# A change to a kernel

A Trainium2 kernel in Tile. Each change is traced through the code before it is run; then its result is given, and at the end why.

## The inputs

From the reference program:

~~~python
D_MODEL = 2048
BATCH = 1
SEQ = 256
DEPTH = 1
DEC_BATCH = 8
DEC_SEQ = 1
PAST_LEN = 2048
PAGE_SIZE = 128
A_CHUNK = 128
A_GROUP_DIM = 128
A_GROUPS = D_MODEL // A_GROUP_DIM
D_A = A_GROUPS * A_GROUP_DIM
B_HEADS = 16
B_HEAD_DIM = 128
D_B = B_HEADS * B_HEAD_DIM
CONV_W = 4
DELTA_CHUNK = 64
D_FF = 4 * D_MODEL
D_IN = 2 * D_A + 4 * D_B + 2 * B_HEADS + 2 * D_MODEL
ALPHA = (2.0 * DEPTH) ** 0.25
BETA_INIT = (8.0 * DEPTH) ** -0.25
LN_EPS = 1e-5
RMS_EPS = 1e-6
kernel_name = "hybrid_gmlp_gated_deltanet_deepnorm_step"
_first_inputs = setup_inputs
_narrow_inputs = setup_inputs
~~~

The reference program's inputs, by name, type and shape:

~~~text
x_prompt: float32 [1, 256, 2048]
x_sample: float32 [8, 1, 2048]
state_conv: float32 [1, 8, 3, 6144]
state_ssm: float32 [1, 8, 16, 128, 128]
w_in: float32 [1, 2048, 16416]
w_s: float32 [1, 16, 128, 128]
b_s: float32 [1, 16, 128]
ln_v_g: float32 [1, 2048]
ln_v_b: float32 [1, 2048]
w_conv: float32 [1, 4, 6144]
a_log: float32 [1, 16]
dt_bias: float32 [1, 16]
w_onorm: float32 [1, 128]
w_proj_a: float32 [1, 2048, 2048]
w_proj_b: float32 [1, 2048, 2048]
w_o: float32 [1, 2048, 2048]
ln1_g: float32 [1, 2048]
ln1_b: float32 [1, 2048]
w_up: float32 [1, 2048, 8192]
w_down: float32 [1, 8192, 2048]
ln2_g: float32 [1, 2048]
ln2_b: float32 [1, 2048]
~~~

## The kernel

This version passes the check below. Parts that the changes do not touch are left out, as marked.

~~~python
from contextlib import ExitStack
import concourse.bass as bass
import concourse.tile as tile
from concourse import mybir
from concourse._compat import with_exitstack
F32 = mybir.dt.float32
F32R = mybir.dt.float32r
AF = mybir.ActivationFunctionType
ALU = mybir.AluOpType
PSUM = bass.MemoryType.PSUM
DRAM = bass.MemoryType.DRAM
P = 128
DM = 2048
KT = 16
TP = 256
TS = 8
T = TP + TS
H = 16
HG = 4
NG = 4
ALPHA = 2.0 ** 0.25
LN_EPS = 1e-5
RMS_EPS = 1e-6
FF_Q = 4
ORDER = "g0 g1 va g2 ga g3 gb u z pa pb wo"
FS_STEP = 1300.0
NUP = 15
NPE = 5
NPOOL = 3
ONV = (5, 10, 14, 15)
START = (("w", 0, 4), ("x", 0, 4), ("w", 4, 8), ("x", 4, 8), ("x", 8, 12), ("b", 1), ("x", 12, 16), ("b", 2), ("b", 3))
LANES = "fdnms"
QB = 5
DB = 6
PSM = 2
PSA = 5
SB = 4
SK = 4
SMB = 4
CVB = 2
RAW = 4
LEAD = 4
BIGB = 6
EB = 8
A_TABLE = 1300.0
V_AHEAD = 3600.0
A_AHEAD = 3000.0
SLACK = 300.0
DMA_LAG = 1700.0
C_CONV = 0
C_LVG = 192
C_LVB = 208
C_L1G = 224
C_L1B = 240
C_L2G = 256
C_L2B = 272
C_ON = 288
NCOL = 289
def stream_plan():
    plan = [("ba", 0)]
    def group(g):
        return [(s, 4 * g + j) for s in ("q", "k", "v") for j in range(HG)]
    for part in ORDER.split():
        kind, _, cut = part.partition(":")
        if kind[0] == "g" and kind[1].isdigit():
            plan += group(int(kind[1]))
        else:
            lo, hi = (int(c) for c in cut.split("-")) if cut else (0, 16)
            plan += [(kind, m) for m in range(lo, hi)]
    for qq in range(FF_Q):
        plan += [("up" if 16 * qq + m >= NUP else "up0", 16 * qq + m) for m in range(16)]
        plan += [("dn%d" % qq, m) for m in range(16)]
    return plan
@with_exitstack
def hybrid_step(ctx: ExitStack, tc: tile.TileContext, I, O):
    nc = tc.nc
    V, S, G_, PE = nc.vector, nc.scalar, nc.gpsimd, nc.tensor
    plan = stream_plan()
    NB = len(plan)
    NH = 2 * NB
    const = ctx.enter_context(tc.tile_pool(name="const", bufs=1))
    bigp = ctx.enter_context(tc.tile_pool(name="big", bufs=BIGB))
    rawp = ctx.enter_context(tc.tile_pool(name="raw", bufs=RAW))
    whp = ctx.enter_context(tc.tile_pool(name="whp", bufs=LEAD + 1))
    wlp = ctx.enter_context(tc.tile_pool(name="wlp", bufs=LEAD))
    ep = ctx.enter_context(tc.tile_pool(name="e", bufs=EB))
    smp = ctx.enter_context(tc.tile_pool(name="sm", bufs=SMB))
    cvp = ctx.enter_context(tc.tile_pool(name="cv", bufs=CVB))
    psm = ctx.enter_context(tc.tile_pool(name="psm", bufs=PSM, space=PSUM))
    psa = ctx.enter_context(tc.tile_pool(name="psa", bufs=PSA, space=PSUM))
    pss = ctx.enter_context(tc.tile_pool(name="pss", bufs=1, space=PSUM))
    pools = {}
    early = ctx.enter_context(ExitStack())
    pools["d"] = early.enter_context(tc.tile_pool(name="dq", bufs=DB))
    pools["q"] = early.enter_context(tc.tile_pool(name="q", bufs=QB))
    pools["s"] = early.enter_context(tc.tile_pool(name="sp", bufs=2))
    dram = ctx.enter_context(tc.tile_pool(name="dram", bufs=1, space=DRAM))
    uid = [0]
    def nm(s):
        uid[0] += 1
        return "%s_%d" % (s, uid[0])
    def big(name, shape=(P, KT, T), dt=F32):
        return bigp.tile(list(shape), dt, tag="big", name=nm(name))
    def qt(name, shape, dt=F32):
        return pools["q"].tile(list(shape), dt, tag="q", name=nm(name))
    def dt_(name, shape):
        return pools["d"].tile(list(shape), F32, tag="d", name=nm(name))
    def spt(name, shape, dt=F32):
        return pools["s"].tile(list(shape), dt, tag=name, name=nm(name))
    def sm(name, shape, dt=F32):
        return smp.tile(list(shape), dt, tag="sm", name=nm(name))
    def et(name, shape=(P, T), dt=F32):
        return ep.tile(list(shape), dt, tag="e", name=nm(name))
    banks = [0]
    def axf(n=1):
        banks[0] -= n
    def ax(shape):
        banks[0] += 1
        return psa.tile(list(shape), F32, tag="ax", name=nm("ax"))
    def st_tile():
        return pss.tile([P, T], F32, tag="st", name=nm("st"))
    clk = {"p": 0.0, "v": 0.0, "a": 0.0, "y": 0.0, "g": 0.0, "d": 0.0}
    rdy = {}
    cur = [{"t": 0.0}]
    def free(ap):
        n = 1
        for x in ap.shape[1:]:
            n *= x
        return n
    def est(e, cost, out, ins, after=0.0):
        t = max(clk[e], after)
        for x in ins:
            if not isinstance(x, float):
                t = max(t, rdy.get(x.tensor.name, 0.0))
        clk[e] = t + cost
        f = clk[e] + 60.0
        rdy[out.tensor.name] = f
        cur[0]["t"] = max(cur[0]["t"], f)
    def dma(q, out, in_, track=True, after=0.0, ready=None, key=None):
        t = max(clk[q], after, rdy.get(in_.tensor.name, 0.0) if ready is None else ready)
        clk[q] = t + (1050.0 if q == "g" else 60.0)
        n = max(out.shape[0] * free(out), in_.shape[0] * free(in_))
        clk["d"] = max(clk["d"], t + 1300.0) + 4.0 * n / 360.0
        f = clk["d"] + (700.0 if out.tensor.name.startswith("raw") else DMA_LAG)
        rdy[key or out.tensor.name] = f
        if track and not out.tensor.name.startswith("out_"):
            cur[0]["t"] = max(cur[0]["t"], f)
        (G_ if q == "g" else nc.sync).dma_start(out=out, in_=in_)
    table = [None]
    TABLED = (AF.Silu, AF.Gelu, AF.Exp, AF.Sqrt, AF.Sigmoid)
    def act_cost(out, func, plain):
        c = 95 + 0.85 * free(out) + (0 if plain else 140)
        if func in TABLED and func != table[0]:
            table[0] = func
            c += A_TABLE
        return c
    def act(out, in_, func, scale=1.0, bias=None, after=0.0):
        plain = isinstance(scale, float) and bias is None
        est("a", act_cost(out, func, plain), out, [in_], after)
        if bias is None:
            S.activation(out=out, in_=in_, func=func, scale=scale)
        else:
            S.activation(out=out, in_=in_, func=func, scale=scale, bias=bias)
    def act_sum(out, in_, func, total):
        est("a", act_cost(out, func, True) + 60.0, out, [in_])
        rdy[total.tensor.name] = rdy[out.tensor.name]
        S.activation(out=out, in_=in_, func=func, accum_out=total)
    def scp(out, in_):
        est("a", act_cost(out, AF.Copy, True), out, [in_])
        S.copy(out=out, in_=in_)
    def vcp(out, in_):
        est("v", 70 + 0.52 * free(out), out, [in_])
        V.tensor_copy(out=out, in_=in_)
    def tt(out, a, b, op, after=0.0):
        est("v", 70 + 1.04 * free(out), out, [a, b], after)
        V.tensor_tensor(out=out, in0=a, in1=b, op=op)
    def ts(out, a, s1, s2, op0, op1=None):
        est("v", 70 + 1.04 * free(out), out, [a])
        if op1 is None:
            V.tensor_scalar(out=out, in0=a, scalar1=s1, scalar2=None, op0=op0)
        else:
            V.tensor_scalar(out=out, in0=a, scalar1=s1, scalar2=s2, op0=op0, op1=op1)
    def stt(out, a, s, b, op0, op1):
        est("v", 130 + 1.04 * free(out), out, [a, b])
        V.scalar_tensor_tensor(out=out, in0=a, scalar=s, in1=b, op0=op0, op1=op1)
    def recip(out, in_):
        est("v", 6.5 * free(out), out, [in_])
        V.reciprocal(out=out, in_=in_)
    def mm(out, lhsT, rhs, start, stop):
        n = free(rhs)
        est("p", max(n * (1.67 if rhs.dtype == F32 else 0.42), 214 if rhs.dtype == F32 else 107), out, [lhsT, rhs])
        PE.matmul(out=out, lhsT=lhsT, rhs=rhs, start=start, stop=stop)
    def tr(out, in_, idt):
        est("p", 109, out, [in_])
        PE.transpose(out, in_, idt)
    def bc_mid(ap, n):
        p, t = ap.shape
        return ap.unsqueeze(1).to_broadcast([p, n, t])
    def rsqrt(out, a, shape, scale=1.0):
        for _ in rsqrt_steps(out, a, shape, scale):
            pass
# ... lines 202 to 215 left out
    cst = const.tile([P, P], F32, name="cst")
    ident = cst
    cols = const.tile([P, NCOL], F32, name="cols")
    ones = const.tile([P, P], F32, name="ones")
    selz = const.tile([P, 255], F32R, name="selz")
    sc8 = const.tile([8, 1], F32, name="sc8")
    rows2 = const.tile([48, 2], F32, name="rows2")
    COL = const.tile([P, 2, 48], F32, name="COL")
    EGC = const.tile([P, 2, H], F32, name="EGC")
    NEG = const.tile([P, 2, H], F32, name="NEG")
    NP = const.tile([P, 6, P], F32, name="NP")
    TI = const.tile([P, 4, P], F32, name="TI")
    KDC = const.tile([P, 2, H], F32, name="KDC")
    EGL = const.tile([P, 2, H], F32, name="EGL")
    QKV = const.tile([P, 3, H, TS], F32, name="QKV")
    QKP = const.tile([P, 3, P], F32, name="QKP")
    ACC = const.tile([P, 2, P], F32, name="ACC")
    ebt = const.tile([P, 6], F32, name="ebt")
    VS = QKV[:, 2]
    MSV = const.tile([P, KT, TS], F32, name="MSV")
    w00 = const.tile([P, H], F32, name="w00")
    bs0 = const.tile([P, H], F32, name="bs0")
    wcv = cols[:, 0:192].rearrange("p (s h t) -> p s h t", s=3, h=16)
    def col(base, m):
        return cols[:, base + m:base + m + 1]
    d_gc = dram.tile([H, T], F32, name="d_gc")
    d_eg = dram.tile([H, T], F32, name="d_eg")
    d_bt = dram.tile([H, T], F32, name="d_bt")
    d_r = dram.tile([NG, 8, T], F32, name="d_r")
    d_n = dram.tile([NG, 2, 4, HG, 32, 32], F32, name="d_n")
    d_t = dram.tile([NG, 2, 4, HG, 8, 4, 32], F32, name="d_t")
    d_p = dram.tile([NG, 2, P, HG, P], F32, name="d_p")
    d_es = dram.tile([2, H * TS], F32, name="d_es")
    d_o = dram.tile([H, P, TP], F32, name="d_o")
    d_ya = dram.tile([KT, P, T], F32, name="d_ya")
    d_sga = dram.tile([KT, P, T], F32, name="d_sga")
    d_sg = dram.tile([KT, P, T], F32, name="d_sg")
    d_z = dram.tile([KT, P, T], F32, name="d_z")
    d_mac = dram.tile([KT, P, T], F32, name="d_mac")
    raw, whi, wlo = {}, {}, {}
    def dma_w(j):
        if j >= NH:
            return
        b, h = divmod(j, 2)
        raw[j] = rawp.tile([P, 8, P], F32, tag="raw", name="raw%d" % j)
        dma("y", out=raw[j], in_=I["wt"][b, :, 8 * h:8 * h + 8, :], after=lo_end.get(j - RAW, 0.0))
    def hi_w(j):
        if j >= NH:
            return
        whi[j] = whp.tile([P, 8, P], F32R, tag="hi", name="hi%d" % j)
        act(whi[j], raw[j], AF.Copy, after=pe_end.get(j - LEAD - 1, 0.0))
    def lo_w(j):
        if j >= NH:
            return
        wlo[j] = wlp.tile([P, 8, P], F32R, tag="lo", name="lo%d" % j)
        tt(wlo[j], raw.pop(j), whi[j].bitcast(F32), ALU.subtract, after=pe_end.get(j - LEAD, 0.0))
        lo_end[j] = clk["v"]
    rhs = {}
    ps_of = {}
    pe_end, lo_end = {}, {}
    def mms(j):
        b, h = divmod(j, 2)
        kind = plan[b][0]
        xh, xl = rhs[kind]
        if h == 0:
            ps_of[b] = psm.tile([P, T + 2], F32, tag="mm", name="mm%d" % b)
        ps = ps_of[b][:, 0:xh.shape[2]]
        hi, lo = whi.pop(j), wlo.pop(j)
        est("p", 24 * 113.0, ps, [hi, lo])
        pe_end[j] = clk["p"]
        for kk in range(8):
            k = 8 * h + kk
            PE.matmul(out=ps, lhsT=hi[:, kk, :], rhs=xh[:, k, :], start=(k == 0), stop=False)
            PE.matmul(out=ps, lhsT=hi[:, kk, :], rhs=xl[:, k, :], start=False, stop=False)
            PE.matmul(out=ps, lhsT=lo[:, kk, :], rhs=xh[:, k, :], start=False, stop=(k == 15))
    lanes = {k: [] for k in LANES}
    done = set()
    slot = [0]
    evacs = []
    main = cur[0]
    def advance(lane):
        while lane:
            name, gen, st = lane[0]
            cur[0] = st
            try:
                st["need"] = next(gen)
                cur[0] = main
                return st["need"]
            except StopIteration:
                cur[0] = main
                lane.pop(0)
                done.add(name)
    def free_now():
        return clk["v"] <= clk["p"] + V_AHEAD and clk["a"] <= clk["p"] + A_AHEAD
    def has_banks(lane, keep):
        need = lane[0][2]["need"]
        return not isinstance(need, int) or banks[0] + need <= PSA - keep
    def step(keep):
        for lane in lanes.values():
            n = 0
            while lane and n < 8 and free_now() and lane[0][2]["t"] <= clk["p"] - SLACK and has_banks(lane, keep):
                n += 1
                if advance(lane) == "wait":
                    break
    def require(name):
        while name not in done:
            own = [ln for ln in lanes.values() if any(c[0] == name for c in ln)]
            if own and has_banks(own[0], 0) and advance(own[0]) != "wait":
                continue
            if not any(lanes.values()):
                raise RuntimeError("no chain " + name)
            for lane in lanes.values():
                if lane and lane not in own and has_banks(lane, 0):
                    advance(lane)
    def run_evacs():
        for gen in list(evacs):
            if next(gen, done) is done:
                evacs.remove(gen)
    def queue(lane, name, gen):
        lanes[lane].append((name, gen, {"t": 0.0, "need": 0}))
    def wait_for(*names):
        while not all(n in done for n in names):
            yield "wait"
    ten = {}
    def split2(hi, lo, src):
        act(hi, src, AF.Copy)
        tt(lo, src, hi.bitcast(F32), ALU.subtract)
    def ba_chain(ps):
        RW = qt("RW", (48, T))
        V.memset(RW[0:32, :], 0.0)
        act(RW[0:16, :], ps[0:16, :], AF.Sigmoid)
        sl = slice(32, 48)
        nx = qt("nx", (48, T))
        dt = rows2[sl, 1:2]
        rl = qt("rl", (48, T))
        act(rl[sl, :], ps[sl, :], AF.Relu, bias=dt)
        act(nx[sl, :], ps[sl, :], AF.Abs, bias=dt)
        dma("g", out=d_bt, in_=RW[0:16, :])
        yield
        z = qt("z", (48, T))
        ea = rows2[sl, 0:1]
        act(z[sl, :], nx[sl, :], AF.Exp, scale=-1.0)
        act(ea, ea, AF.Exp)
        t = qt("t", (48, T))
# ... lines 360 to 377 left out
        yield
        V.tensor_tensor_scan(out=RW[sl, :], data0=t[sl, :], data1=rl[sl, :], initial=0.0, op0=ALU.mult, op1=ALU.add)
        act(z[sl, :], RW[sl, :], AF.Exp)
        dma("g", out=d_gc, in_=RW[sl, :])
        dma("g", out=d_eg, in_=z[sl, :])
        yield 1
        pc = ax([P, 2, 48])
        for c in range(2):
            tr(pc[:, c, :], RW[0:48, c * P:(c + 1) * P], ident[0:48, 0:48])
        for i, src in enumerate((z[sl, TP:T], RW[0:16, TP:T])):
            dma("g", out=d_es[i].rearrange("(h b) -> h b", b=TS), in_=src)
        yield
        for i in range(2):
# ... lines 391 to 441 left out
        def flush():
            for ps, c, i in pend:
                act(ten["vtok"][i][:, c], ps, AF.Copy)
                axf()
            pend.clear()
# ... lines 447 to 470 left out
    def flat(G, b0, shape):
        v = G[:, b0:b0 + 4, :].rearrange("p a t -> p (a t)")[:, 0:1024]
        return v.rearrange("p (c h d) -> p c h d", c=2, h=HG)
    def vsam(G):
        v = G[:, 8:12, :].rearrange("p a t -> p (a t)")[:, 1024:1056]
        return v.rearrange("p (h b) -> p h b", h=HG)
    def norm_chain(g):
        G = ten["G%d" % g]
        h0 = HG * g
        hs = slice(h0, h0 + HG)
        X = G[:, 12:16, :]
# ... lines 482 to 488 left out
        def wv(t):
            return wcv[:, :, hs, t].unsqueeze(3).to_broadcast([P, 3, HG, TS])
# ... lines 491 to 502 left out
        for i in range(6):
# ... lines 504 to 522 left out
            yield
        a = et("a", (8, T))
        ts(a, st[0:8, :], RMS_EPS, None, ALU.add)
        r = et("r", (8, T))
        yield from rsqrt_steps(r, a, (8, T), scale=sc8)
        dma("g", out=d_r[g], in_=r)
        yield
# ... lines 530 to 535 left out
        dma("y", out=X, in_=d_r[g, 0:4, :].partition_broadcast(P))
        scp(out=QKV[:, 1, hs, :], in_=G[:, 4:8, TP:T])
        yield
        yield
        tt(G[:, 0:4, :], G[:, 0:4, :], X, ALU.mult)
        yield
        scp(out=QKV[:, 0, hs, :], in_=G[:, 0:4, TP:T])
        scp(out=QKV[:, 2, hs, :], in_=vsam(G))
        yield
    def delta_chain(g):
        yield from wait_for("ba", "n%d" % g)
        G = ten["G%d" % g]
        h0 = HG * g
        hs = slice(h0, h0 + HG)
        R, kd = flat(G, 8, 4), flat(G, 12, 4)
        qd = G[:, 4:8, 0:P]
        nd, tdd = d_n[g], d_t[g]
        yield 2
        D = [dt_("D", (P, HG, P)) for _ in range(2)]
        for c in range(2):
            dma("y", out=D[c], in_=d_gc[hs, c * P:(c + 1) * P].partition_broadcast(P))
        bN = sm("bN", (P, 32))
        for kq in range(4):
            dma("y", out=bN[32 * kq:32 * kq + 32, :],
                in_=d_bt[hs, 0:TP].rearrange("h (x i) -> x h i", i=32))
        pv = [ax([P, 4, P]) for _ in range(2)]
        for c in range(2):
            for a in range(4):
                tr(pv[c][:, a, :], R[:, c, a, :], ident)
        yield
        for c in range(2):
# ... lines 567 to 570 left out
            yield
        for c in range(2):
            act(D[c], D[c], AF.Exp)
            G_.affine_select(out=D[c], in_=D[c], pattern=[[0, HG], [1, P]], base=0, channel_multiplier=-1,
                             compare_op=ALU.is_ge, fill=0.0)
        Pm = []
        def diag_out(c):
            for a in range(4):
                s_ = slice(32 * a, 32 * a + 32)
                dma("y", out=nd[c, a].rearrange("h j i -> j h i"), in_=Pm[c][s_, :, s_])
        for c in range(2):
            yield 2
            pp, pa = ax([P, HG, P]), ax([P, HG, P])
            for h in range(HG):
                kc = G[:, 4 + h, c * P:(c + 1) * P]
                mm(out=pp[:, h, :], lhsT=kc, rhs=kc, start=True, stop=True)
                mm(out=pa[:, h, :], lhsT=kc, rhs=G[:, h, c * P:(c + 1) * P], start=True, stop=True)
            yield
            pm = dt_("P", (P, HG, P))
            tt(pm, pp, D[c], ALU.mult)
            tt(D[c], pa, D[c], ALU.mult)
            axf(2)
            Pm.append(pm)
        yield 2
        pk = [ax([P, HG, P]) for _ in range(2)]
        for c in range(2):
            for h in range(HG):
                tr(pk[c][:, h, :], G[:, 4 + h, c * P:(c + 1) * P], ident)
        for c in range(2):
            diag_out(c)
            dma("y", out=d_p[g, c], in_=Pm[c])
        Pm = None
        yield
        for h in range(HG):
            act(kd[:, 0, h, :], pk[0][:, h, :], AF.Copy, scale=KDC[:, 0, h0 + h:h0 + h + 1])
        axf()
        yield
        for h in range(HG):
            act(kd[:, 1, h, :], pk[1][:, h, :], AF.Copy, scale=KDC[:, 1, h0 + h:h0 + h + 1])
        axf()
        dma("y", out=qd, in_=d_eg[hs, P:2 * P].partition_broadcast(P))
        yield
        N = [dt_("N", (P, 16, 32)) for _ in range(2)]
        ndf = nd.rearrange("c a h j i -> (c a h) j i")
        for s in range(2):
            for kq in range(4):
                dma("y", out=N[s][32 * kq:32 * kq + 32], in_=ndf[:, 16 * s:16 * s + 16, :])
        yield
        tt(qd, G[:, 0:4, P:2 * P], qd, ALU.mult)
        yield
        Tt = G[:, 0, 0:256].rearrange("p (k i) -> p k i", i=32)
        dma("y", out=Tt, in_=I["eye"])
        yield
        yield
        tt(Tt, Tt, bc_mid(bN, 8), ALU.mult)
        for s in range(2):
            tt(N[s], N[s], bc_mid(bN, 16), ALU.mult)
        yield
        cost = 0.0
        tmp = None
        for j in range(31):
            n, m = 31 - j, j // 4 + 1
            if tmp is None:
                tmp = et("tmp", (P, 256))
            tv = tmp[:, 0:n * m].rearrange("p (m n) -> p m n", n=n)
            src = N[j // 16][:, j % 16, j + 1:32]
            tt(tv, bc_mid(src, m), Tt[:, 0:m, j].unsqueeze(2).to_broadcast([P, m, n]), ALU.mult)
            tt(Tt[:, 0:m, j + 1:32], Tt[:, 0:m, j + 1:32], tv, ALU.subtract)
            cost += 2 * (130 + 1.05 * n * m)
            if cost > FS_STEP and j < 30:
                cost, tmp = 0.0, None
                yield
        yield
        for kq in range(4):
            dma("y", out=tdd.rearrange("c a h k q i -> (c a h) k q i")[:, :, kq, :], in_=Tt[32 * kq:32 * kq + 32])
        N = tmp = bN = None
        yield
        yield
        if g:
            yield from wait_for("f%d" % (g - 1))
        load_blocks(g, 0)
        yield
        yield
        queue("f", "f%d" % g, final_chain(g, D))
    def pair(b, a):
        return (0, 3, 5)[b] + a - b - 1
    def load_blocks(g, c):
        for h in range(HG):
            sh = slice(32 * h, 32 * h + 32)
            dma("y", out=TI[sh, :, sh], in_=d_t[g][c, :, h].rearrange("a k q i -> (k q) a i"))
        for b in range(3):
            for h in range(HG):
                sh = slice(32 * h, 32 * h + 32)
                o = pair(b, b + 1)
                dma("y", out=NP[sh, o:o + 3 - b, sh],
                    in_=d_p[g, c, 32 * b:32 * b + 32, h, 32 * b + 32:P].rearrange("j (a i) -> j a i", i=32))
    def solve(Rc, vn):
        for a in range(4):
            if a:
                yield 1
                ps = ax([P, P])
                for b in range(a):
                    mm(out=ps, lhsT=NP[:, pair(b, a), :], rhs=Rc[:, b, :], start=(b == 0), stop=(b == a - 1))
                yield
                tt(Rc[:, a, :], Rc[:, a, :], ps, ALU.subtract)
                axf()
            yield 1
            pt = ax([P, P])
            mm(out=pt, lhsT=TI[:, a, :], rhs=Rc[:, a, :], start=True, stop=True)
            yield
            act(Rc[:, a, :], pt, AF.Copy)
            axf()
            yield
            at = rdy[Rc.tensor.name]
            for h in range(HG):
                dma("y", out=vn[32 * a:32 * a + 32, h], in_=Rc[32 * h:32 * h + 32, a, :], ready=at, key="vn",
                    track=(a == 3))
    def final_chain(g, Am):
        G = ten.pop("G%d" % g)
        h0 = HG * g
        hs = slice(h0, h0 + HG)
        R, kd = flat(G, 8, 4), flat(G, 12, 4)
        sv = flat(G, 0, 4)
        s1, vn = sv[:, 0], sv[:, 1]
        qd = G[:, 4:8, 0:P]
        ks = G[:, 4:8, P:2 * P]
        yield from solve(R[:, 0], vn)
        load_blocks(g, 1)
        yield
        yield 2
        ps1, po = ax([P, HG, P]), ax([P, HG, P])
        for h in range(HG):
            mm(out=ps1[:, h, :], lhsT=kd[:, 0, h, :], rhs=vn[:, h, :], start=True, stop=True)
        for h in range(HG):
            mm(out=po[:, h, :], lhsT=Am[0][:, h, :], rhs=vn[:, h, :], start=True, stop=True)
        yield
        act(s1, ps1, AF.Copy)
# ... lines 708 to 711 left out
        for h in range(HG):
            mm(out=pks[:, h, :], lhsT=G[:, 4 + h, P:2 * P], rhs=s1[:, h, :], start=True, stop=True)
        yield
        for h in range(HG):
            act(ks[:, h, :], pks[:, h, :], AF.Copy, scale=NEG[:, 1, h0 + h:h0 + h + 1])
        axf()
        yield
        at = rdy[G.tensor.name]
        for a in range(4):
            for h in range(HG):
                dma("y", out=vn[32 * h:32 * h + 32, a], in_=ks[32 * a:32 * a + 32, h], ready=at)
        yield
        yield
        tt(R[:, 1], R[:, 1], vn, ALU.add)
        yield from solve(R[:, 1], vn)
        yield
        yield 2
        po, ps2 = ax([P, HG, P]), ax([P, HG, P])
        for h in range(HG):
            mm(out=po[:, h, :], lhsT=qd[:, h, :], rhs=s1[:, h, :], start=True, stop=False)
            mm(out=po[:, h, :], lhsT=Am[1][:, h, :], rhs=vn[:, h, :], start=False, stop=True)
        for h in range(HG):
            mm(out=ps2[:, h, :], lhsT=kd[:, 1, h, :], rhs=vn[:, h, :], start=True, stop=True)
        yield
        act(R[:, 1], po, AF.Copy)
        for h in range(HG):
            stt(s1[:, h, :], s1[:, h, :], EGL[:, 1, h0 + h:h0 + h + 1], ps2[:, h, :], ALU.mult, ALU.add)
        axf(2)
        dma("g", out=O["ssm_p"][hs].rearrange("h k v -> k h v"), in_=s1)
        yield
        ss = et("ss", (P, 2, HG))
        for c in range(2):
            for h in range(HG):
                act_sum(kd[:, c, h, :], R[:, c, h, :], AF.Square, ss[:, c, h:h + 1])
            yield
        a = et("oa", (P, 2, HG))
        ts(a, ss, 1.0 / P, RMS_EPS, ALU.mult, ALU.add)
        r = et("or", (P, 2, HG))
        yield from rsqrt_steps(r, a, (P, 2, HG))
        yield
        for c in range(2):
            tt(R[:, c], R[:, c], r[:, c].unsqueeze(2).to_broadcast([P, HG, P]), ALU.mult)
        yield 2
        pt = [ax([P, HG, P]) for _ in range(2)]
# ... lines 756 to 764 left out
    def load_state(i, pool, bufs):
        t = pool.tile([P, SK, P], F32, tag="s", bufs=bufs, name=nm("Ss"))
        dma("y", out=t, in_=I["ssm"][:, SK * i:SK * i + SK, :], track=False)
        return t
    def sample_chain():
        yield from wait_for("ba", "n0", "n1", "n2", "n3")
        st = {i: load_state(i, pools["s"], SB) for i in range(SB)}
        NT = P // SK
# ... lines 773 to 795 left out
        e, be, ne, kq, ss, rr = (ebt[:, i:i + 1] for i in range(6))
# ... lines 797 to 819 left out
    def ya_chain():
        yield from wait_for("f2")
        hi, lo = big("yah", dt=F32R), big("yal", dt=F32R)
        t = {}
# ... lines 824 to 834 left out
    def yb_chain():
        yield from wait_for("f3", "samp", "ya")
        hi, lo = big("ybh", dt=F32R), big("ybl", dt=F32R)
        t = {}
# ... lines 839 to 858 left out
        for _ in range(3):
# ... lines 860 to 872 left out
    def ft(name, shape):
        return pools["f"].tile(list(shape), F32, tag="l", bufs=7, name=nm(name))
    ln = {}
    def ln_begin(r):
        st = st_tile()
        mm(out=st, lhsT=ones, rhs=r[:, 0, :], start=True, stop=True)
        c = ft("lc", (P, T))
        act(c, st, AF.Copy, scale=1.0 / P)
        ln["c"] = c
        ln["s1"] = ft("ls1", (P, T))
        ln["s2"] = ft("ls2", (P, T))
    def ln_sub(r, m):
        tt(r[:, m, :], r[:, m, :], ln["c"], ALU.subtract)
    def ln_sq(r, m):
        if m == 0:
            act(ln["s2"], r[:, 0, :], AF.Square)
            return None
        sq = et("lsq", (P, T))
        act(sq, r[:, m, :], AF.Square)
        return sq
    def ln_acc(r, m, sq):
        if m == 0:
            vcp(out=ln["s1"], in_=r[:, 0, :])
        else:
            tt(ln["s1"], ln["s1"], r[:, m, :], ALU.add)
            tt(ln["s2"], ln["s2"], sq, ALU.add)
# ... lines 899 to 913 left out
        rsqrt(rs, a, (P, T), scale=sign)
        ln.clear()
        return md, rs
    def evac_ba(b, m, ps):
        pb = qt("pb", (48, T))
        act(pb, ps[0:48, :], AF.Copy)
        queue("n", "ba", ba_chain(pb))
        yield
# ... lines 922 to 934 left out
    def evac_qkv(b, kind, m, ps):
# ... lines 936 to 938 left out
        if jj == 0:
# ... lines 940 to 944 left out
            ten["tail%d" % g] = cvp.tile([P, 3, HG, 11], F32, tag="tail", name="tail%d" % g)
        G = ten["G%d" % g]
        tail = ten["tail%d" % g]
        cv = et("cv", (P, 3 + T))
        G_.memset(cv[:, 0:3], 0.0)
        cb = 4 * (16 * s + m)
        act(cv[:, 3:3 + T], ps, AF.Copy)
        ac = et("ac", (P, TP))
        act(ac, ps[:, 0:TP], AF.Copy, scale=col(cb, 3))
        yield
        for t in (2, 1, 0):
            stt(ac, cv[:, t:t + TP], col(cb, t), ac, ALU.mult, ALU.add)
        G_.tensor_copy(out=tail[:, s, j, :], in_=cv[:, 3 + TP - 3:3 + T])
        yield
        if s == 2:
            vp = G[:, 8:12, :].rearrange("p a t -> p (a t)")[:, 0:1024].rearrange("p (x h i) -> p x h i", h=HG, i=32)
            act(vp[:, :, j, :], ac.rearrange("p (x i) -> p x i", i=32), AF.Silu)
        else:
            act(G[:, jj, 0:TP], ac, AF.Silu)
        if jj == 11:
            queue("n", "n%d" % g, norm_chain(g))
            queue("d", "d%d" % g, delta_chain(g))
    def evac_u(b, m, ps):
        gu = et("gu")
        act(gu, ps, AF.Gelu)
        pm = ax([P, 2, P])
        for c in range(2):
            mm(out=pm[:, c, :], lhsT=ten["vtok"][m // 4][:, c, m % 4, :], rhs=ten["ws"][m // 2][0][:, m % 2, :], start=True, stop=True)
        bsv = ten["ws"].pop(m // 2)[1][:, 1, :] if m % 2 else ten["ws"][m // 2][1][:, 0, :]
        yield
        mx = et("mx", (P, 2, P))
        tt(mx, pm, bc_mid(bsv, 2), ALU.add)
        axf()
        tt(gu[:, 0:TP], mx.rearrange("p c t -> p (c t)"), gu[:, 0:TP], ALU.mult)
        tt(gu[:, TP:T], MSV[:, m, :], gu[:, TP:T], ALU.mult)
        dma("g", out=d_ya[m], in_=gu)
        if m == 15:
            ten.pop("vtok")
            queue("s", "ya", ya_chain())
    def load_ws(i):
        w = et("ws", (P, 2, P))
        dma("y", out=w, in_=I["wst"][:, 2 * i:2 * i + 2, :])
        G_.affine_select(out=w, in_=w, pattern=[[0, 2], [1, P]], base=0, channel_multiplier=-1,
                         compare_op=ALU.is_ge, fill=0.0)
        bs = et("bs", (P, 2, P))
        dma("y", out=bs, in_=I["b_s"][2 * i:2 * i + 2, :].partition_broadcast(P))
        ten.setdefault("ws", {})[i] = (w, bs)
    def evac_gate(b, kind, m, ps):
        sg = et("sg")
        act(sg, ps, AF.Sigmoid)
        dma("g", out=(d_sga if kind == "ga" else d_sg)[m], in_=sg)
        yield
    def evac_pa(b, m, ps):
        t = ten["mc"].pop(m)[0]
        tt(t, ps, t, ALU.mult)
        dma("g", out=d_mac[m], in_=t)
        yield
    def evac_z(b, m, ps):
        sz = et("sz")
        act(sz, ps, AF.Silu)
        dma("g", out=d_z[m], in_=sz)
        if m == 15:
            queue("s", "yb", yb_chain())
        yield
    def load_mc(kind, m):
        t = [et("mc")]
        if kind == "pa":
            dma("y", out=t[0], in_=d_sga[m])
        else:
            dma("y", out=t[0], in_=d_mac[m])
            t.append(et("sgb"))
            dma("y", out=t[1], in_=d_sg[m])
        ten.setdefault("mc", {})[m] = t
    def evac_pb(b, m, ps):
        if m == 0:
            rhs["wo"] = (big("mh", dt=F32R), big("ml", dt=F32R))
        t, sg = ten["mc"].pop(m)
        tt(sg, ps, sg, ALU.mult)
        tt(t, t, sg, ALU.add)
        hi, lo = rhs["wo"]
        act(hi[:, m, :], t, AF.Copy)
        yield
        tt(lo[:, m, :], t, hi[:, m, :].bitcast(F32), ALU.subtract)
    def evac_wo(b, m, ps):
        if m == 0:
            early.close()
            pools["f"] = ctx.enter_context(tc.tile_pool(name="ff", bufs=1))
# ... lines 1032 to 1075 left out
    def x1_chain():
# ... lines 1077 to 1079 left out
        x1l = pools["f"].tile([P, KT, T], F32R, tag="x1l", name="x1l")
# ... lines 1081 to 1144 left out
    def ln_tail(r):
# ... lines 1146 to 1150 left out
        p2 = psm.tile([P, T + 2], F32, tag="mm", name="mmln")[:, 0:T]
# ... lines 1152 to 1165 left out
        def sub(eng):
            lo, hi = subs.pop(0) if eng is V else subs.pop()
            eng.tensor_tensor(out=r[:, lo:hi, :], in0=r[:, lo:hi, :], in1=bc_mid(md, hi - lo), op=ALU.add)
        for _ in range(NPOOL):
# ... lines 1170 to 1194 left out
    def evac(b):
        kind, m = plan[b]
        ps = ps_of.pop(b)
        if kind != "up0":
            ps = ps[:, 0:T]
        if kind == "ba":
            return evac_ba(b, m, ps)
        elif kind == "va":
            return evac_va(b, m, ps)
        elif kind in "qkv":
            return evac_qkv(b, kind, m, ps)
        elif kind == "u":
            return evac_u(b, m, ps)
        elif kind in ("ga", "gb"):
            return evac_gate(b, kind, m, ps)
        elif kind == "pa":
            return evac_pa(b, m, ps)
        elif kind == "pb":
            return evac_pb(b, m, ps)
        elif kind == "z":
            return evac_z(b, m, ps)
        elif kind == "wo":
            return evac_wo(b, m, ps)
        elif kind in ("up", "up0"):
            return evac_up(b, m, ps)
        else:
            return evac_dn(b, int(kind[2:]), m, ps)
    with tc.manual_schedule():
# ... lines 1223 to 1226 left out
        raw[0] = rawp.tile([P, 8, P], F32, tag="raw", name="raw0")
        for part in START:
            if part[0] == "w":
                sl = slice(*part[1:])
                dma("y", out=raw[0][:, sl, :], in_=I["wt"][0, :, sl, :])
            elif part[0] == "x":
                sl = slice(*part[1:])
                dma("y", out=xs[:, sl, :], in_=I["xt"][:, sl, :])
            else:
                dma_w(part[1])
        dma("y", out=cst, in_=I["cst"])
        dma("y", out=rows2, in_=I["rows2"])
        dma("y", out=cols, in_=I["cols"])
        dma("g", out=w00, in_=I["w00"].partition_broadcast(P))
        dma("g", out=bs0, in_=I["bs0"].partition_broadcast(P))
        G_.memset(ones, 1.0)
        G_.memset(selz.bitcast(F32), 0.0)
        G_.memset(selz.bitcast(F32)[:, 127:128], 1.0)
        G_.memset(NP, 0.0)
        G_.memset(TI, 0.0)
        G_.memset(sc8, 1.0)
        G_.memset(sc8[0:4, :], float(P) ** -0.5)
        whi[0] = whp.tile([P, 8, P], F32R, tag="hi", name="hi0")
        wlo[0] = wlp.tile([P, 8, P], F32R, tag="lo", name="lo0")
        for part in START:
            if part[0] == "w":
                sl = slice(*part[1:])
                split2(whi[0][:, sl, :], wlo[0][:, sl, :], raw[0][:, sl, :])
                if part[2] == 8:
                    raw.pop(0)
                    dma_w(RAW)
            elif part[0] == "x":
                for k in range(part[1], part[2], 2):
                    split2(xh[:, k:k + 2, :], xl[:, k:k + 2, :], xs[:, k:k + 2, :])
            elif part[1] < LEAD:
                hi_w(part[1])
                if part[1] < LEAD - 1:
                    lo_w(part[1])
                    dma_w(part[1] + RAW)
        xs = None
        for j in range(NH):
            slot[0] = j
            b, h = divmod(j, 2)
            kind, m = plan[b]
            if j == 40:
                dma("g", out=O["conv_keep"], in_=I["conv_keep"])
            if h == 0 and b + 2 < NB and plan[b + 2] == ("u", 0):
                load_ws(0)
            if h == 0:
# ... lines 1276 to 1281 left out
                    if m == 0:
                        require("ya" if kind == "pa" else "yb")
                    load_mc(kind, m)
                elif kind == "up" and m == NUP:
                    require("x1")
            mms(j)
            step(1 if any(k == "u" for k, _ in plan[b:b + 4]) else 0)
            hi_w(j + LEAD)
            lo_w(j + LEAD - 1)
            dma_w(j + LEAD - 1 + RAW)
            run_evacs()
            if h == 1:
                gen = evac(b)
                if next(gen, done) is not done:
                    evacs.append(gen)
        while evacs:
            run_evacs()
_OUT_SHAPES = {
    "y": (P, KT, T),
    "tails": (P, 3, H, 11),
    "ssm_p": (H, P, P),
    "v_s": (P, KT, TS),
# ... lines 1304 to 1306 left out
def arrange(inputs):
    import numpy as np
    f = {k: np.asarray(v) for k, v in inputs.items()}
    f32 = np.float32
    w_in = f["w_in"][0]
    plan = stream_plan()
    wt = np.zeros((len(plan), P, KT, P), f32)
    def put(b, w):
        wt[b] = w.reshape(KT, P, -1).transpose(1, 0, 2)
    cut = {"u": 0, "va": 2048, "q": 4096, "k": 6144, "v": 8192, "z": 10240, "ga": 12320, "gb": 14368}
    for b, (kind, m) in enumerate(plan):
        if kind == "ba":
            wt[b, :, :, 0:16] = w_in[:, 12288:12304].reshape(KT, P, 16).transpose(1, 0, 2)
            wt[b, :, :, 32:48] = w_in[:, 12304:12320].reshape(KT, P, 16).transpose(1, 0, 2)
        elif kind in cut:
            c = cut[kind] + P * m
# ... lines 1323 to 1326 left out
        else:
            qq = int(kind[2:])
            put(b, f["w_down"][0][DM * qq:DM * (qq + 1), P * m:P * m + P])
    x = np.concatenate([f["x_prompt"][0], f["x_sample"][:, 0]], axis=0)
    xt = np.ascontiguousarray(x.T.reshape(KT, P, T).transpose(1, 0, 2))
    def cvec(v):
        return v[0].reshape(-1, P).T
    cols = np.concatenate(
        [f["w_conv"][0].reshape(4, 48, P).transpose(2, 1, 0).reshape(P, 192)]
        + [cvec(f[n]) for n in ("ln_v_g", "ln_v_b", "ln1_g", "ln1_b", "ln2_g", "ln2_b", "w_onorm")], axis=1)
    rows2 = np.zeros((48, 2), f32)
    rows2[32:48, 0] = f["a_log"][0]
    rows2[32:48, 1] = f["dt_bias"][0]
    cst = np.eye(P, dtype=f32)
    eye = np.eye(32, dtype=f32).reshape(8, 4, 32).transpose(1, 0, 2)
    eye = np.ascontiguousarray(np.broadcast_to(eye[:, None], (4, 32, 8, 32))).reshape(P, 8, 32)
    sc = f["state_conv"][0]
    return {
        "wt": wt,
        "xt": xt,
        "cols": np.ascontiguousarray(cols),
        "rows2": rows2,
        "cst": cst,
        "eye": eye,
        "sconv": np.ascontiguousarray(sc.reshape(TS, 3, 3, H, P).transpose(4, 2, 3, 1, 0)),
        "conv_keep": np.ascontiguousarray(sc[:, 1:]),
        "ssm": np.ascontiguousarray(f["state_ssm"][0].transpose(1, 0, 2, 3)).reshape(P, P, P),
        "wst": np.ascontiguousarray(f["w_s"][0].transpose(2, 0, 1)),
        "b_s": np.ascontiguousarray(f["b_s"][0]),
        "w00": np.ascontiguousarray(f["w_s"][0][:, 0, 0]),
        "bs0": np.ascontiguousarray(f["b_s"][0][:, 0]),
    }
def assemble(r):
    import numpy as np
    y = r["y"].transpose(2, 1, 0).reshape(T, DM)
    tails = r["tails"].transpose(3, 1, 2, 0).reshape(11, 3 * DM)
    conv_s = np.concatenate([r["conv_keep"], tails[3:, None]], axis=1)
    v_s = r["v_s"].transpose(2, 1, 0).reshape(TS, DM)
    return (
        np.ascontiguousarray(y[:TP])[None],
        np.ascontiguousarray(y[TP:])[:, None],
        np.ascontiguousarray(tails[:3])[None, None],
        r["ssm_p"][None, None],
        np.ascontiguousarray(v_s)[None, :, None],
        conv_s[None],
        np.ascontiguousarray(r["ssm_s"].reshape(H, TS, P, P).transpose(1, 0, 2, 3))[None],
    )
def kernel(**inputs):
    import concourse.bacc as _bacc
    from concourse.bass_utils import run_bass_kernel_spmd as _run
    arrays = arrange(inputs)
    nc = _bacc.Bacc("TRN2", target_bir_lowering=False, num_devices=1)
    ins = {n: nc.dram_tensor("in_" + n, a.shape, mybir.dt.from_np(a.dtype), kind="ExternalInput").ap()
           for n, a in arrays.items()}
    outs = {n: nc.dram_tensor("out_" + n, s, F32, kind="ExternalOutput").ap() for n, s in _OUT_SHAPES.items()}
    with tile.TileContext(nc) as tc:
        hybrid_step(tc, ins, outs)
    r = _run(nc, [{"in_" + n: a for n, a in arrays.items()}], core_ids=[0])
    return assemble({n: r.results[0]["out_" + n] for n in _OUT_SHAPES})
~~~

## The check

Each version is built for the chip and then run in the instruction-level simulator with its race detector on. The run must end, and the outputs must be finite and agree with the reference within bounds. A version can fail by a data race, a semaphore race, a deadlock, NaN or inf, wrong values, a read of memory that it has not written, or a refusal by the build. The simulator fills memory that was never written with NaN and refuses most reads of bytes that still belong to an earlier tile. Tile gives a tile its slot at its first write; tiles of one tag take their slots in the order in which the code first writes them, while other ready work may be reordered; a deadlock over slots is found when the kernel is built.

## Change 1, to the kernel above

~~~diff
--- before.py
+++ after.py
@@ -46,7 +46,7 @@
 V_AHEAD = 3600.0
 A_AHEAD = 3000.0
 SLACK = 300.0
-DMA_LAG = 1700.0
+DMA_LAG = 1000.0
 C_CONV = 0
 C_LVG = 192
 C_LVB = 208
@@ -55,7 +55,8 @@
 C_L2G = 256
 C_L2B = 272
 C_ON = 288
-NCOL = 289
+C_HM = 289
+NCOL = 293
 def stream_plan():
     plan = [("ba", 0)]
     def group(g):
@@ -136,13 +137,13 @@
         f = clk[e] + 60.0
         rdy[out.tensor.name] = f
         cur[0]["t"] = max(cur[0]["t"], f)
-    def dma(q, out, in_, track=True, after=0.0, ready=None, key=None):
-        t = max(clk[q], after, rdy.get(in_.tensor.name, 0.0) if ready is None else ready)
+    def dma(q, out, in_, track=True, after=0.0):
+        t = max(clk[q], after, rdy.get(in_.tensor.name, 0.0))
         clk[q] = t + (1050.0 if q == "g" else 60.0)
         n = max(out.shape[0] * free(out), in_.shape[0] * free(in_))
         clk["d"] = max(clk["d"], t + 1300.0) + 4.0 * n / 360.0
         f = clk["d"] + (700.0 if out.tensor.name.startswith("raw") else DMA_LAG)
-        rdy[key or out.tensor.name] = f
+        rdy[out.tensor.name] = f
         if track and not out.tensor.name.startswith("out_"):
             cur[0]["t"] = max(cur[0]["t"], f)
         (G_ if q == "g" else nc.sync).dma_start(out=out, in_=in_)
@@ -242,8 +243,9 @@
     d_eg = dram.tile([H, T], F32, name="d_eg")
     d_bt = dram.tile([H, T], F32, name="d_bt")
     d_r = dram.tile([NG, 8, T], F32, name="d_r")
-    d_n = dram.tile([NG, 2, 4, HG, 32, 32], F32, name="d_n")
-    d_t = dram.tile([NG, 2, 4, HG, 8, 4, 32], F32, name="d_t")
+    d_n = dram.tile([NG, 2, HG, 4, 32, 32], F32, name="d_n")
+    d_t = dram.tile([NG, 2, 8, 64, 32], F32, name="d_t")
+    d_y = dram.tile([NG, 3, P, HG, P], F32, name="d_y")
     d_p = dram.tile([NG, 2, P, HG, P], F32, name="d_p")
     d_es = dram.tile([2, H * TS], F32, name="d_es")
     d_o = dram.tile([H, P, TP], F32, name="d_o")
@@ -555,9 +557,10 @@
         for c in range(2):
             dma("y", out=D[c], in_=d_gc[hs, c * P:(c + 1) * P].partition_broadcast(P))
         bN = sm("bN", (P, 32))
-        for kq in range(4):
-            dma("y", out=bN[32 * kq:32 * kq + 32, :],
-                in_=d_bt[hs, 0:TP].rearrange("h (x i) -> x h i", i=32))
+        for c in range(2):
+            dma("y", out=bN[64 * c:64 * c + 64, :],
+                in_=d_bt[hs, c * P:(c + 1) * P].rearrange("h (a i) -> h a i", i=32).unsqueeze(0)
+                .to_broadcast([4, HG, 4, 32]))
         pv = [ax([P, 4, P]) for _ in range(2)]
         for c in range(2):
             for a in range(4):
@@ -574,10 +577,6 @@
             G_.affine_select(out=D[c], in_=D[c], pattern=[[0, HG], [1, P]], base=0, channel_multiplier=-1,
                              compare_op=ALU.is_ge, fill=0.0)
         Pm = []
-        def diag_out(c):
-            for a in range(4):
-                s_ = slice(32 * a, 32 * a + 32)
-                dma("y", out=nd[c, a].rearrange("h j i -> j h i"), in_=Pm[c][s_, :, s_])
         for c in range(2):
             yield 2
             pp, pa = ax([P, HG, P]), ax([P, HG, P])
@@ -596,11 +595,15 @@
         for c in range(2):
             for h in range(HG):
                 tr(pk[c][:, h, :], G[:, 4 + h, c * P:(c + 1) * P], ident)
-        for c in range(2):
-            diag_out(c)
+        dg = et("dg", (P, 2, HG, 32))
+        for c in range(2):
             dma("y", out=d_p[g, c], in_=Pm[c])
-        Pm = None
-        yield
+            for a in range(4):
+                s_ = slice(32 * a, 32 * a + 32)
+                scp(out=dg[s_, c], in_=Pm[c][s_, :, s_])
+        Pm = pm = None
+        yield
+        dma("y", out=nd.rearrange("c h a j i -> (a j) c h i"), in_=dg)
         for h in range(HG):
             act(kd[:, 0, h, :], pk[0][:, h, :], AF.Copy, scale=KDC[:, 0, h0 + h:h0 + h + 1])
         axf()
@@ -611,10 +614,10 @@
         dma("y", out=qd, in_=d_eg[hs, P:2 * P].partition_broadcast(P))
         yield
         N = [dt_("N", (P, 16, 32)) for _ in range(2)]
-        ndf = nd.rearrange("c a h j i -> (c a h) j i")
         for s in range(2):
-            for kq in range(4):
-                dma("y", out=N[s][32 * kq:32 * kq + 32], in_=ndf[:, 16 * s:16 * s + 16, :])
+            for c in range(2):
+                ndf = nd[c].rearrange("h a j i -> (h a) j i")[:, 16 * s:16 * s + 16, :]
+                dma("y", out=N[s][64 * c:64 * c + 64], in_=ndf.unsqueeze(0).to_broadcast([4, 16, 16, 32]))
         yield
         tt(qd, G[:, 0:4, P:2 * P], qd, ALU.mult)
         yield
@@ -641,8 +644,8 @@
                 cost, tmp = 0.0, None
                 yield
         yield
-        for kq in range(4):
-            dma("y", out=tdd.rearrange("c a h k q i -> (c a h) k q i")[:, :, kq, :], in_=Tt[32 * kq:32 * kq + 32])
+        for c in range(2):
+            dma("y", out=tdd[c].rearrange("k p i -> p k i"), in_=Tt[64 * c:64 * c + 64])
         N = tmp = bN = None
         yield
         yield
@@ -655,16 +658,31 @@
     def pair(b, a):
         return (0, 3, 5)[b] + a - b - 1
     def load_blocks(g, c):
-        for h in range(HG):
-            sh = slice(32 * h, 32 * h + 32)
-            dma("y", out=TI[sh, :, sh], in_=d_t[g][c, :, h].rearrange("a k q i -> (k q) a i"))
-        for b in range(3):
-            for h in range(HG):
-                sh = slice(32 * h, 32 * h + 32)
-                o = pair(b, b + 1)
-                dma("y", out=NP[sh, o:o + 3 - b, sh],
-                    in_=d_p[g, c, 32 * b:32 * b + 32, h, 32 * b + 32:P].rearrange("j (a i) -> j a i", i=32))
-    def solve(Rc, vn):
+        W = dt_("W", (P, 4, P))
+        dma("y", out=W[:, 0:3, :], in_=d_p[g, c, 0:96].rearrange("(b j) h i -> (j h) b i", b=3))
+        dma("y", out=W[:, 3, :], in_=d_t[g, c].rearrange("k (q h a) i -> (k q h) (a i)", q=4, h=HG))
+        ten["W"] = W
+    def spread_blocks():
+        W = ten.pop("W")
+        hm = cols[:, C_HM:C_HM + 4]
+        for b in range(4):
+            n = 32 * (3 - b) if b < 3 else P
+            o = NP[:, pair(b, b + 1):pair(b, b + 1) + 3 - b, :] if b < 3 else TI
+            tt(o.rearrange("p a (i h) -> p (a i) h", h=4), W[:, b, P - n:P].unsqueeze(2).to_broadcast([P, n, 4]),
+               bc_mid(hm, n), ALU.mult)
+    def repack(t, src, to_blocks, dst):
+        if to_blocks:
+            dma("y", out=t, in_=src)
+        else:
+            dma("y", out=t.rearrange("(a i) h v -> (i h) a v", a=4), in_=src)
+        yield
+        yield
+        if to_blocks:
+            dma("y", out=dst, in_=t.rearrange("(a i) h v -> (i h) a v", a=4))
+        else:
+            dma("y", out=dst, in_=t)
+        yield
+    def solve(Rc):
         for a in range(4):
             if a:
                 yield 1
@@ -681,10 +699,6 @@
             act(Rc[:, a, :], pt, AF.Copy)
             axf()
             yield
-            at = rdy[Rc.tensor.name]
-            for h in range(HG):
-                dma("y", out=vn[32 * a:32 * a + 32, h], in_=Rc[32 * h:32 * h + 32, a, :], ready=at, key="vn",
-                    track=(a == 3))
     def final_chain(g, Am):
         G = ten.pop("G%d" % g)
         h0 = HG * g
@@ -694,9 +708,12 @@
         s1, vn = sv[:, 0], sv[:, 1]
         qd = G[:, 4:8, 0:P]
         ks = G[:, 4:8, P:2 * P]
-        yield from solve(R[:, 0], vn)
+        spread_blocks()
+        yield
+        yield from solve(R[:, 0])
         load_blocks(g, 1)
-        yield
+        yield from repack(d_y[g, 0], R[:, 0], False, vn)
+        spread_blocks()
         yield 2
         ps1, po = ax([P, HG, P]), ax([P, HG, P])
         for h in range(HG):
@@ -716,14 +733,11 @@
             act(ks[:, h, :], pks[:, h, :], AF.Copy, scale=NEG[:, 1, h0 + h:h0 + h + 1])
         axf()
         yield
-        at = rdy[G.tensor.name]
-        for a in range(4):
-            for h in range(HG):
-                dma("y", out=vn[32 * h:32 * h + 32, a], in_=ks[32 * a:32 * a + 32, h], ready=at)
-        yield
+        yield from repack(d_y[g, 1], ks, True, vn)
         yield
         tt(R[:, 1], R[:, 1], vn, ALU.add)
-        yield from solve(R[:, 1], vn)
+        yield from solve(R[:, 1])
+        yield from repack(d_y[g, 2], R[:, 1], False, vn)
         yield
         yield 2
         po, ps2 = ax([P, HG, P]), ax([P, HG, P])
@@ -957,8 +971,8 @@
         G_.tensor_copy(out=tail[:, s, j, :], in_=cv[:, 3 + TP - 3:3 + T])
         yield
         if s == 2:
-            vp = G[:, 8:12, :].rearrange("p a t -> p (a t)")[:, 0:1024].rearrange("p (x h i) -> p x h i", h=HG, i=32)
-            act(vp[:, :, j, :], ac.rearrange("p (x i) -> p x i", i=32), AF.Silu)
+            vp = G[:, 8:12, :].rearrange("p a t -> p (a t)")[:, 0:1024].rearrange("p (x i h) -> p x i h", h=HG, i=32)
+            act(vp[:, :, :, j], ac.rearrange("p (x i) -> p x i", i=32), AF.Silu)
         else:
             act(G[:, jj, 0:TP], ac, AF.Silu)
         if jj == 11:
@@ -1242,8 +1256,6 @@
         G_.memset(ones, 1.0)
         G_.memset(selz.bitcast(F32), 0.0)
         G_.memset(selz.bitcast(F32)[:, 127:128], 1.0)
-        G_.memset(NP, 0.0)
-        G_.memset(TI, 0.0)
         G_.memset(sc8, 1.0)
         G_.memset(sc8[0:4, :], float(P) ** -0.5)
         whi[0] = whp.tile([P, 8, P], F32R, tag="hi", name="hi0")
@@ -1285,15 +1297,15 @@
                 elif kind == "up" and m == NUP:
                     require("x1")
             mms(j)
-            step(1 if any(k == "u" for k, _ in plan[b:b + 4]) else 0)
             hi_w(j + LEAD)
             lo_w(j + LEAD - 1)
-            dma_w(j + LEAD - 1 + RAW)
             run_evacs()
             if h == 1:
                 gen = evac(b)
                 if next(gen, done) is not done:
                     evacs.append(gen)
+            step(1 if any(k == "u" for k, _ in plan[b:b + 4]) else 0)
+            dma_w(j + LEAD - 1 + RAW)
         while evacs:
             run_evacs()
 _OUT_SHAPES = {
@@ -1334,12 +1346,13 @@
     cols = np.concatenate(
         [f["w_conv"][0].reshape(4, 48, P).transpose(2, 1, 0).reshape(P, 192)]
         + [cvec(f[n]) for n in ("ln_v_g", "ln_v_b", "ln1_g", "ln1_b", "ln2_g", "ln2_b", "w_onorm")], axis=1)
+    cols = np.concatenate([cols, np.tile(np.eye(4, dtype=f32), (32, 1))], axis=1)
     rows2 = np.zeros((48, 2), f32)
     rows2[32:48, 0] = f["a_log"][0]
     rows2[32:48, 1] = f["dt_bias"][0]
     cst = np.eye(P, dtype=f32)
     eye = np.eye(32, dtype=f32).reshape(8, 4, 32).transpose(1, 0, 2)
-    eye = np.ascontiguousarray(np.broadcast_to(eye[:, None], (4, 32, 8, 32))).reshape(P, 8, 32)
+    eye = np.ascontiguousarray(np.broadcast_to(eye[None, :, None], (2, 4, 16, 8, 32))).reshape(P, 8, 32)
     sc = f["state_conv"][0]
     return {
         "wt": wt,
~~~

### Trace

1. Hunks in order.
- `DMA_LAG`: estimate only.
- `C_HM = 289`, `NCOL = 293`: `cols` gains 4 columns.
- `dma`: drops `ready`, `key`.
- DRAM: `d_n` becomes [NG,2,HG,4,32,32], `d_t` becomes [NG,2,8,64,32], `d_y` is new.
- `bN` load: two DMAs of 64 partitions from a broadcast source.
- `diag_out` is replaced by `scp` into `dg` (tag e) and one store to `nd`.
- `N` loads: 64 partitions each, broadcast source.
- `Tt` store into `tdd[c]`.
- `load_blocks` fills `W` (tag d). `spread_blocks` writes `NP` and `TI` on VectorE. `repack` goes through `d_y`.
- `solve` loses its `vn` DMAs, and `final_chain` calls the new helpers.
- `evac_qkv`: v layout becomes (x i h).
- Memsets of `NP` and `TI` are removed.
- Main loop: `step` and `dma_w` move after the evacuations.
- `arrange`: head mask columns and a new `eye`.

2. Constants and callers. Is the mask placed where it is read? 192 + 6·16 + 1 = 289 columns, plus 4 gives 293. The mask is `hm[p,h] = (p%4 == h)`, at columns 289..292. Every printed use of `ready=` and `key=` is removed with its loop.

3. Partition meaning in the substitution. The new partition is p = 64c + 16q + 4h + a.
- `bN`: source [4,HG,4,32] per c gives (q,h,a), token 128c + 32a + i.
- `N[s]`: rows (h a), broadcast over q, j = 16s..16s+15.
- `eye`: [c,q,16,8,32], row (q,k) is e_{4k+q}.
- `tdd[c]`: p in 0..63 is (q h a), and `load_blocks` splits it `(q h a)`.

All four agree, and the recurrence over j reads only its own partition.

4. `dg`. The tile is 2·4·32·4 = 1024 B, below the 1056 B of a (P,T) tile of tag e. `scp` reads and writes partitions 0, 32, 64, 96, the same on both sides, and all 128 partitions of both c are written before the store. The store target merges `(a j)` from "c h a j i". Strides are a = 1024 and j = 32 with size 32, so 32·32 = 1024 and the merge is one stride. `(h a)` in `ndf` has h = 4096 = 4·1024, which also merges.

5. v layout. `vp[:, :, :, j]` writes column 128x + 4i + j. `R[:, c, a, :]` is block x = 4c + a, and after `tr` its partitions are (i h). This matches `hm` with h innermost. The evacuation of `pv` lies in lines 567 to 570 of delta_chain, which are left out. The diff does not touch them, and whether they depend on the order (h i) cannot be settled here.

6. `spread_blocks` against the removed memsets. Does it write everything `solve` reads? For b = 0, n = 96 and slots 0..2. For b = 1, n = 64 and slots 3..4. For b = 2, n = 32 and slot 5. For b = 3, `TI` is written whole with n = 128. Each output covers all 128 partitions and all columns, with zeros coming from the mask. The input `W[:, b, P-n:P]` starts at column 32(b+1), as the old load did. Both VectorE inputs are in SBUF and start at partition 0, so the quadrant hang rule does not apply. No unwritten byte is read.

7. `load_blocks`, first DMA: `d_p[g, c, 0:96].rearrange("(b j) h i -> (j h) b i", b=3)`. Strides are row 512, h 128, i 1. j has stride 512 = 4·128, so `(j h)` is one dimension of step 128 and count 128, and b has step 16384. This is expressible as a single access pattern.

8. `load_blocks`, second DMA: `d_t[g, c].rearrange("k (q h a) i -> (k q h) (a i)", q=4, h=HG)`. Strides are k 2048, q 512, h 128, a 32, i 1. `(k q h)`: 2048 = 4·512 and 512 = 4·128, so it merges. `(a i)` is 128 contiguous elements. The partition is (4k+q, h), equal to (j h). This one closes.

9. `repack` views: `t.rearrange("(a i) h v -> (i h) a v", a=4)` on [128,4,128]. i has step 512 = 4·128, so it merges. The first call stores R[:,0] as (i h),a,v and reloads `vn` as token,h,v. The second stores `ks` and reloads in block form for `tt(R[:, 1], R[:, 1], vn)`. Each call has its own `d_y` slice, and Tile orders the load after the store through the DRAM tile's history. The regions of G are unchanged: `vn` is flat columns 512..1023 of rows 0:4.

10. Shapes of the broadcast loads. `bN[64c:64c+64]` is [64,32] against a source of [4,4,4,32], 2048 elements on each side. Source strides are 0, 264, 32, 1, so four dimensions that do not merge. `N` is [64,16,32] against [4,16,16,32], with strides 0, 1024, 32, 1. The old `bN` load paired [32,32] with [8,4,32], a three-dimensional source of differing shape. A repeated source is allowed by the Trainium skill's page "DMA: Bandwidth & Descriptors". The same page warns that a leading broadcast of 4 confines the DMA to at most 4 engines, which is a cost in time only. On a limit to the number of dimensions, the Trainium skill does not say. The store to `nd` also has four dimensions (steps 32, 16384, 4096, 1), matching `dg` in shape. No printed line makes these illegal.

11. Slots of tag d, DB = 6. delta g writes D0, D1, P0, P1 (4), then N0, N1 (6). `W` comes after `N = tmp = bN = None`, when P0, P1, N0 and N1 are finished, so D0, D1 and W make 3.
- final g holds D0 until its `Am[0]` matmul and D1 until the last `Am[1]` matmul, and holds W0.
- delta g+1 writes D0', D1' (5 with W0), then P0' (6).
- P1' needs W0 released, which requires `spread_blocks` of final g.

12. Is that `spread_blocks` traced before P1'? Lane f is stepped first. W0's readers are at the start of final g, gated by an estimated time. delta g+1 needs several yields and chain `n(g+1)` before it reaches P1', so W0 is normally read by then.

13. W1 of final g comes after `solve(R[:, 0])`. If delta g+1 holds D', P0', P1' with D of g, the count is 6. W1 then waits for P0', whose readers (`scp`, the `d_p` store) must be traced before W1's DMA on the sync queue under `manual_schedule`.
- The readers are traced one `yield 2` after P1'. A W1 traced inside that gap sits ahead of the `d_p` store on the same queue, forming a cycle.
- With D, D', N0, N1 live, the count is also 6, through j = 15 of the 31-step recurrence. A W1 traced there is followed by `spread_blocks` on VectorE ahead of later recurrence steps. N0 frees only after j = 15, so this too is a cycle.

14. Can those overlaps occur? Groups arrive as g0, g1, va, g2, ga, g3. Lane d is serial, so delta 1 starts the moment delta 0 queues f0, provided n1 is done. g1 follows g0 by 12 blocks, 24·2712 ≈ 65 µs. delta 0 has about 20 steps and several DMA round trips, so n1 is plausibly done by then.
- `solve` is about 14 short steps (matmul, `tt`, `act`) with no DMA, reaching W1 after roughly 10 to 20 µs.
- delta 1 needs D loads, exp, matmuls, the `nd` store and its lag before N, which takes longer.
- W1 most likely falls before N, and near P'. The gap of step 13 is a single yield wide.

15. Loop reorder. `evac_u` takes `ax` before `step` now, and `keep` still reserves a bank. `dma_w` still follows `lo_w` of the slot it reuses.

16. Weighing. Layouts, merges and written coverage all close. Remaining risks, none certain: a slot cycle on tag d that depends on trace timing, a refusal of four-dimensional broadcast DMAs, and the unseen `pv` evacuation. The riskiest new access is `NP`/`TI` without memsets, closed by the full-tile `tt` in `spread_blocks`. The forecast is a pass, with a deadlock as the likeliest failure.

Verdict before the run: it passes the check (chance of passing: 50 in 100).

### Result

The version deadlocked.

~~~text
DeadlockException: Deadlock detected!
Tile W_152_3614 (needed by I-3615, InstDMACopy from kernel.py::149) is waiting for a slot of tag 'd' of pool 'dq' (bufs=6); all of that tag's slots are held by D_121_3155, D_122_3156, D_76_2015, D_77_2016, N_147_3568, N_148_3569.
If the tiles on a line above must be live at the same time, raise bufs= for their tag or give some of them another tag.
  line 1395, in kernel: with tile.TileContext(nc) as tc:
~~~

## Trying a fix

Step 13's second case is this one: W_152_3614 is the W that final_chain loads for chunk 1, D_76 and D_77 are its Am, and D_121, D_122, N_147 and N_148 belong to the next delta_chain. W needs storage outside tag d; the idle s1 half of G supplies it.

~~~diff
--- before.py
+++ after.py
@@ -605,4 +605,5 @@
         yield
         dma("y", out=nd.rearrange("c h a j i -> (a j) c h i"), in_=dg)
+        dg = None
         for h in range(HG):
             act(kd[:, 0, h, :], pk[0][:, h, :], AF.Copy, scale=KDC[:, 0, h0 + h:h0 + h + 1])
@@ -652,5 +653,5 @@
         if g:
             yield from wait_for("f%d" % (g - 1))
-        load_blocks(g, 0)
+        load_blocks(G, g, 0)
         yield
         yield
@@ -658,6 +659,6 @@
     def pair(b, a):
         return (0, 3, 5)[b] + a - b - 1
-    def load_blocks(g, c):
-        W = dt_("W", (P, 4, P))
+    def load_blocks(G, g, c):
+        W = flat(G, 0, 4)[:, 0]
         dma("y", out=W[:, 0:3, :], in_=d_p[g, c, 0:96].rearrange("(b j) h i -> (j h) b i", b=3))
         dma("y", out=W[:, 3, :], in_=d_t[g, c].rearrange("k (q h a) i -> (k q h) (a i)", q=4, h=HG))
@@ -712,5 +713,5 @@
         yield
         yield from solve(R[:, 0])
-        load_blocks(g, 1)
+        load_blocks(G, g, 1)
         yield from repack(d_y[g, 0], R[:, 0], False, vn)
         spread_blocks()
~~~

W now takes no slot, so tag d peaks at two D, two D' and two P' or N', six of six. Flat columns 0 to 511 hold only the finished Tt before W0, and s1 is written after W1 is spread; vn is disjoint. No space is added. Remaining risks are a deadlock over another tag, since estimates shift, and the unseen pv evacuation. A pass is likelier than not. Chance of passing: 72 in 100.

The patched version was refused by the build.

~~~text
ValueError: Unable to balance aps with more than 3 dims for APs bN_78_2019 and d_bt_121 with shapes [64, 1, 1, 32] and [4, 4, 4, 32]; aps [[32, 64], [1, 1], [1, 1], [1, 32]] and [[0, 4], [264, 4], [32, 4], [1, 32]]
  Generated at kernel.py:149
  line 1396, in kernel: with tile.TileContext(nc) as tc:
~~~

### A second try, on top of the first

The slot deadlock is gone; the build now stops at a fault it hid, the one step 10 left open. The message pairs bN_78_2019 (64 partitions, 32 elements) with d_bt_121, whose steps 0, 264, 32 and 1 have counts 4, 4, 4 and 32. No neighbouring pair merges: 264 is not 4 times 32, and the repeat has step 0. Four dimensions remain where three are allowed. The change's `.to_broadcast([4, HG, 4, 32])` brought this in when it folded the repeat over q into the load. A repair has to write the repeat as one DMA per group of 16 partitions, which keeps the order (c, q, h, a). The broadcast load of `N[s]` and the store of `dg` to `nd` are also written with four dimensions. Theirs could merge to three, but both are mended alike so that neither relies on it.

~~~diff
--- before.py
+++ after.py
@@ -559,7 +559,8 @@
         bN = sm("bN", (P, 32))
         for c in range(2):
-            dma("y", out=bN[64 * c:64 * c + 64, :],
-                in_=d_bt[hs, c * P:(c + 1) * P].rearrange("h (a i) -> h a i", i=32).unsqueeze(0)
-                .to_broadcast([4, HG, 4, 32]))
+            for q in range(4):
+                lo = 64 * c + 16 * q
+                dma("y", out=bN[lo:lo + 16, :],
+                    in_=d_bt[hs, c * P:(c + 1) * P].rearrange("h (a i) -> h a i", i=32))
         pv = [ax([P, 4, P]) for _ in range(2)]
         for c in range(2):
@@ -604,5 +605,5 @@
         Pm = pm = None
         yield
-        dma("y", out=nd.rearrange("c h a j i -> (a j) c h i"), in_=dg)
+        dma("y", out=nd.rearrange("c h a j i -> (a j) (c h) i"), in_=dg.rearrange("p c h i -> p (c h) i"))
         dg = None
         for h in range(HG):
@@ -619,5 +620,7 @@
             for c in range(2):
                 ndf = nd[c].rearrange("h a j i -> (h a) j i")[:, 16 * s:16 * s + 16, :]
-                dma("y", out=N[s][64 * c:64 * c + 64], in_=ndf.unsqueeze(0).to_broadcast([4, 16, 16, 32]))
+                for q in range(4):
+                    lo = 64 * c + 16 * q
+                    dma("y", out=N[s][lo:lo + 16], in_=ndf)
         yield
         tt(qd, G[:, 0:4, P:2 * P], qd, ALU.mult)
~~~

Each bN source is now [4, 4, 32] and each N source [16, 16, 32]; the dg store has (c h) as one step, since 16384 is 4 times 4096. All have three dimensions, and every partition 64c + 16q + 4h + a gets the same row as intended. The printed loads of W, the Tt store and the repack copies already have three or fewer. The extra DMAs shift the estimates, so another slot cycle is possible, and wrong values could come from the unseen pv evacuation. A pass is likelier. Chance of passing: 74 in 100.

The patched version passed the check.

The run confirms that the patched version builds and gives right values in the simulator; it was not run on a chip. The patch cures both faults. `W0` now waits for the `Tt` store and `W1` for `W0`'s readers; the folded `bN` and `N` loads go. `dg = None` and the `N` and `dg` rewrites are not proven alone. A larger `DB` might also serve, space permitting.

"No neighbouring pair merges" is false: steps 32 and 1 merge, but `bN`'s 32-element rows split them. "A repair has to write the repeat as one DMA per group of 16 partitions" is too strict: a DRAM layout in which (h a) is one step would also leave three dimensions. "hold only the finished Tt" omits spent queries; `s1` is half of `flat(G, 0, 4)`, not of `G`.

## Why change 1 failed

Tiles that live together must fit in their tag's `bufs`; the build's message gives this rule. The passing kernel had the same `D` and `N`, but its `load_blocks` wrote straight into `TI` and `NP` in `const` and needed no seventh slot.

The second rule is also the build's: a DMA must come down to at most three dimensions once its two sides are matched. Before the change each `bN` load wrote one repeat, so its source had no step of 0.

On a chip. The build stops while the instructions are being ordered, so no program exists and nothing reaches a chip.

The trace in hindsight. Step 13 found the cycle, and step 14 dismissed it: "W1 most likely falls before N, and near P'." That order was estimated without running the clocks. It assumed that both chains start together and that `solve` takes "roughly 10 to 20 µs". But `step` advances a chain only when its time is behind `clk["p"] - SLACK` and `has_banks` holds, and `solve` has 7 bank requests and 18 yields. No printed line orders `load_blocks(g, 1)` before the `N` loads, so a peak of 7 against 6 stood open. Step 16 did name a deadlock as the likeliest failure, but still forecast a pass on that unproved order.

Step 14's "about 14 short steps" is right for the work in `solve` (7 matmul groups, 3 `tt`, 4 `act`), but a chain advances by yields. Its claim that the way to `N` "takes longer" is unsupported: the printed lines of `delta_chain` show 12 yields before the `N` loads, against 19 in `final_chain` before `load_blocks(g, 1)`.

Step 10 wrote out the `bN` load's four dimensions and step 16 kept their refusal as a risk, which the first try's run bore out. Step 10's "four dimensions that do not merge" holds only once the source is matched to the rows of `bN`.

To carry over. When a change adds a tile to a tag shared by interleaved chains, count the worst overlap against `bufs`. If it exceeds the slots and only estimated clocks, not a `wait_for`, keep the chains apart, treat the slot deadlock as open. When a load folds a repeat into its source, count the dimensions left after both sides are matched.
